# A change to a kernel

A Trainium2 kernel in raw Bass. Each change is traced through the code before it is run; then its result is given, and at the end why.

## The inputs

From the reference program:

~~~python
D_MODEL = 1024
BATCH = 1
SEQ = 1024
DEPTH = 2
ALPHA = (2 * DEPTH) ** 0.25
BETA = (8 * DEPTH) ** -0.25
N_EVEN = (DEPTH + 1) // 2
N_ODD = DEPTH // 2
CHUNK = 128
A_WIDTH = D_MODEL // 2
A_GROUPS = 4
A_GROUP_DIM = A_WIDTH // A_GROUPS
B_HEADS = 8
B_KV_HEADS = 2
B_HEAD_DIM = (D_MODEL // 2) // B_HEADS
CMP_STRIDE = 16
CMP_BLOCK = 2 * CMP_STRIDE
SEL_BLOCK = 64
N_SELECT = 16
WINDOW = 512
Q_BLOCK = 128
N_BUCKETS = 32
MAX_DISTANCE = 1024
CONV_WIDTH = 31
FFN_HIDDEN = ((8 * D_MODEL // 3 + 255) // 256) * 256
PROJ_WIDTH = 2 * A_WIDTH + B_HEADS * B_HEAD_DIM + 6 * B_KV_HEADS * B_HEAD_DIM + 3 * B_HEADS
NEG_INF = -1e30
FORCE = 1e9
kernel_name = "hybrid_gmlp_nsa_conformer_deepnorm"
~~~

The reference program's inputs, by name, type and shape:

~~~text
x: float32 [1, 1024, 1024]
rel_bias: float32 [32, 8]
hyb_w_in: float32 [1, 1024, 2328]
hyb_w_out: float32 [1, 1024, 1024]
gmlp_ln_g: float32 [1, 512]
gmlp_ln_b: float32 [1, 512]
gmlp_w_s: float32 [1, 4, 128, 128]
gmlp_b_s: float32 [1, 4, 128]
cmp_pe_k: float32 [1, 32, 64]
cmp_w1_k: float32 [1, 2048, 64]
cmp_w2_k: float32 [1, 64, 64]
cmp_pe_v: float32 [1, 32, 64]
cmp_w1_v: float32 [1, 2048, 64]
cmp_w2_v: float32 [1, 64, 64]
conv_w_in: float32 [1, 1024, 2048]
conv_b_in: float32 [1, 2048]
conv_dw_w: float32 [1, 31, 1024]
conv_dw_b: float32 [1, 1024]
conv_ln_g: float32 [1, 1024]
conv_ln_b: float32 [1, 1024]
conv_w_out: float32 [1, 1024, 1024]
conv_b_out: float32 [1, 1024]
ffn_w_gate: float32 [2, 1024, 2816]
ffn_w_up: float32 [2, 1024, 2816]
ffn_w_down: float32 [2, 2816, 1024]
norm_mix_g: float32 [2, 1024]
norm_mix_b: float32 [2, 1024]
norm_ffn_g: float32 [2, 1024]
norm_ffn_b: float32 [2, 1024]
~~~

## The kernel

This version passes the check below. Parts that the changes do not touch are left out, as marked.

~~~python
from contextlib import ExitStack
import numpy as np
import concourse.bass as bass
import concourse.mybir as mybir
from concourse.alu_op_type import AluOpType as ALU
F32 = mybir.dt.float32
F32R = mybir.dt.float32r
BF16 = mybir.dt.bfloat16
ACT = mybir.ActivationFunctionType
P = 128
D = 1024
SEQ = 1024
KT = D // P
TT = SEQ // P
HALF = 512
# ... lines 16 to 20 left out
HEADS = 8
KV_HEADS = 2
G = HEADS // KV_HEADS
# ... lines 24 to 27 left out
N_CMP = SEQ // CMP_STRIDE - 1
# ... lines 29 to 39 left out
FG = FT // 2
CONV_W = 31
PAD = CONV_W - 1
PE_TAPS = 7
DVE_TAPS = CONV_W - PE_TAPS
RING = 6
RAWS = 2
# ... lines 47 to 51 left out
class Chunk:
    def __init__(self, slot, raw, number, landed, before):
        self.slot, self.raw, self.number, self.landed, self.before = slot, raw, number, landed, before
        self.used = before + 1
class Stream:
    def __init__(self):
        self.count, self.uses, self.landed = 0, [0] * RING, [0] * RAWS
# ... lines 59 to 65 stand in the diff
            self.uses[slot] += 1
        return out
    def loop(self, slots, trips):
        first = self.take(slots)
        for _ in range(trips - 1):
            self.take(slots)
        per = len(slots)
        assert per % RAWS == 0 and len(set(slots)) == per
        def trip(n):
            return [Chunk(c.slot, c.raw, per * n + c.number, (16 * per // RAWS) * n + c.landed, n + c.before)
                    for c in first]
# ... lines 77 to 89 left out
    return r
GROUP_COUNT = {"w_out": KT // 2, "ffn0": FG, "conv_out": KT // 2, "ffn1": FG}
NORM_OF = {"w_out": 1, "ffn0": 2, "conv_out": 3, "ffn1": 4}
UNITS = [(i, kv) for kv in range(KV_HEADS) for i in range(TT)]
def window(i):
# ... lines 95 to 101 stand in the diff
        first = len(steps)
        steps += [(u, j * P, P, "sel", j) for j in range(i + 1)]
        k0, nk = window(i)
        steps += [(u, SEQ + j * P, P, "win", k0 // P + j) for j in range(nk // P)]
        steps.append((u, SEQ + WINDOW + P, min(N_CMP, 8 * i + 7), "cmp", 0))
        of.append((first, len(steps)))
    return steps, of
STEPS, STEPS_OF = key_tiles()
def attention_order():
    def softmax(u):
        out = []
        for g in range(G):
            out += [("logits", u, g)] + ([("norm", u, g - 1)] if g else [])
        return out + [("norm", u, G - 1)]
    order = softmax(0)
    for u in range(len(UNITS)):
        nxt = softmax(u + 1) if u + 1 < len(UNITS) else []
        first, last = STEPS_OF[u]
        m, n = 0, last - first
        for k in range(n):
            order.append(("step", u, first + k))
            to = min(len(nxt), -(-len(nxt) * (k + 1) // max(1, n - LEAD)))
# ... lines 124 to 128 left out
    return order + [("out", len(UNITS) - 1, 0)]
def build(nc, a):
    ring = plan()
    at, here = {}, [(nc.sbuf_base + 63) // 64 * 64]
    def sb(name, shape, dt=F32, offset=None):
        size = int(np.prod(shape[1:])) * (2 if dt == BF16 else 4)
        if offset is None:
            offset = here[0]
            here[0] += (size + 31) // 32 * 32
        assert offset + size <= nc.sbuf_usable_end, name
        at[name] = offset
        return nc.alloc_sbuf_tensor_at(name, shape, dt, offset=offset)
    resid = sb("resid", [P, TT, D])
    xt_hi = sb("xt_hi", [P, KT, SEQ], F32R)
    xt_lo = sb("xt_lo", [P, KT, SEQ], F32R)
    wt_hi = sb("wt_hi", [P, RING, D], F32R)
    wt_lo = sb("wt_lo", [P, RING, D], F32R)
    wt_raw = sb("wt_raw", [P, RAWS, D])
    ident = sb("ident", [P, P])
    ident_b = sb("ident_b", [P, P], BF16)
    ones_m = sb("ones_m", [P, P])
# ... lines 150 to 157 stand in the diff
    v_stats = sb("v_stats", [P, TT, 6])
    w2 = sb("w2", [P, 2, DH])
    pe_col = sb("pe_col", [P, 2, CMP_BLOCK])
    hid = sb("hid", [P, 2, 64])
    pe_bias = sb("pe_bias", [P, 2])
    row_ok = sb("row_ok", [P, 1])
    q_t = sb("q_t", [P, 4, SEQ])
    ks = sb("ks", [P, KV_HEADS, 2, SEQ], F32R)
    vg = sb("vg", [P, TT, VG])
    cr = sb("cr", [P, 2, SEQ])
    low = sb("low", [P, 2, G, 3])
    den = sb("den", [P, 2, G, 3])
    inv = sb("inv", [P, 2, G, 3])
    kc = sb("kc", [P, KV_HEADS, 64], F32R)
    vc = sb("vc", [64, KV_HEADS, DH])
    o = at["q_t"]
# ... lines 174 to 179 left out
    u_act = sb("u_act", [P, SEQ], F32, o + 10240)
    o = at["vg"]
# ... lines 182 to 184 left out
    rows = sb("rows", [40, P], F32, o + 5152)
    qs = sb("qs", [P, 2, 2, G, P], F32R, at["cr"])
    o = at["resid"]
    mix_a = sb("mix_a", [P, GROUPS, SEQ], F32, o)
    v_tok = sb("v_tok", [P, TT, A_WIDTH], F32, o + 16384)
# ... lines 190 to 199 stand in the diff
    gate_act = sb("gate_act", [P, SEQ], F32, misc + 16384)
    h_f = sb("h_f", [P, SEQ], F32, misc + 20480)
    ln_g = sb("ln_g", [P, D], F32, misc + 33792)
    ln_b = sb("ln_b", [P, D], F32, misc + 37888)
    acc = sb("acc", [P, KT, SEQ], F32, misc)
    taps = sb("taps", [P, KT, CONV_W], F32, misc + 32768)
# ... lines 206 to 212 stand in the diff
    tap_w = sb("tap_w", [P, CONV_W + 1], F32, at["wt_hi"] + 4 * D * 4 + 2 * PE_TAPS * P * 4)
    diag = sb("diag", [P, 2, PE_TAPS, P], F32, at["wt_hi"] + 4 * D * 4)
    ps = nc.alloc_psum_tensor("ps", [P, 8, HALF], F32)
    def sem(*names):
        made = [nc.alloc_semaphore(n) for n in names]
        return made if len(made) > 1 else made[0]
    def sems(name, keys):
        return {k: nc.alloc_semaphore(f"{name}_{k}") for k in keys}
    x_in, w_in, w_used = sems("x_in", range(TT)), sems("w_in", range(RAWS)), sems("w_used", range(RING))
    w_hi, w_lo = sem("w_hi", "w_lo")
# ... lines 223 to 229 stand in the diff
    vg_done, vg_out, feat_act, feat_dve = sem("vg_done", "vg_out", "feat_act", "feat_dve")
    u_mul, mix_done, mix_add, a_hi, a_lo, gates_ok = sem("u_mul", "mix_done", "mix_add", "a_hi", "a_lo", "gates_ok")
    cmp_done, cmp_act, cmp_dve = sem("cmp_done", "cmp_act", "cmp_dve")
    qs_ok, s_done, s_min, p_exp, p_norm = sem("qs_ok", "s_done", "s_min", "p_exp", "p_norm")
    pt_done, pt_copied, pv_done, o_hi, o_lo = sem("pt_done", "pt_copied", "pv_done", "o_hi", "o_lo")
    y_done, y_free = sems("y_done", GROUP_COUNT), sems("y_free", GROUP_COUNT)
    silu_done, h_prod, h_hi, h_lo = (sems(n, range(DEPTH)) for n in ("silu_done", "h_prod", "h_hi", "h_lo"))
    tap_in, tap_t, tap_ok, outb_in, outb_ok = sem("tap_in", "tap_t", "tap_ok", "outb_in", "outb_ok")
    glu_sig, glu_free, conv_v, pad_ok = sem("glu_sig", "glu_free", "conv_v", "pad_ok")
    diag_ok, part_done, part_added, tap_w_ok = sem("diag_ok", "part_done", "part_added", "tap_w_ok")
    mean_ok, cen, sq_ok, sq_used, var_sd, nrm, act_ok, act_hi, act_lo = sem(
        "mean_ok", "cen", "sq_ok", "sq_used", "var_sd", "nrm", "act_ok", "act_hi", "act_lo")
    out_done = sem("out_done")
# ... lines 243 to 246 left out
    def tile_cols(t):
        return slice(t * P, (t + 1) * P)
    def raw(c):
        return wt_raw[:, c.raw, :]
    def load_chunk(sp, c, pieces):
        if not (isinstance(c.number, int) and c.number <= RAWS):
            sp.wait_ge(w_lo, c.number - RAWS)
        for dst, src in pieces:
            sp.dma_start(dst, src).then_inc(w_in[c.raw], 16)
    def split_hi(act, c):
        act.wait_ge(w_in[c.raw], c.landed)
        if not (isinstance(c.before, int) and c.before == 0):
            act.wait_ge(w_used[c.slot], c.before)
        nc.scalar.copy(wt_hi[:, c.slot, :], raw(c)).then_inc(w_hi, 1)
    def split_lo(dve, c):
        dve.wait_ge(w_hi, c.number)
        nc.vector.tensor_tensor(wt_lo[:, c.slot, :], raw(c), wt_hi[:, c.slot, :], ALU.subtract).then_inc(w_lo, 1)
    def feature_product(pe, c, b):
        pe.wait_ge(w_lo, c.number)
        for k in range(KT):
            hi, lo = wt_hi[:, c.slot, tile_cols(k)], wt_lo[:, c.slot, tile_cols(k)]
            for n, (w, x) in enumerate(((hi, xt_hi), (hi, xt_lo), (lo, xt_hi))):
                for h in range(2):
                    last = nc.tensor.matmul(ps[:, b + h, :], w, x[:, k, h * HALF:(h + 1) * HALF],
                                            start=(k == 0 and n == 0), stop=(k == KT - 1 and n == 2))
        last.then_inc(w_used[c.slot], 1)
    def token_product(pe, name, cs, left, group, turn=False):
        pe.wait_ge(w_lo, cs[1].number)
        for t in range(TT):
            for h in range(2):
                q = 2 * t + h
                pe.wait_ge(y_free[name], 16 * group + (q + 1))
                cols_h = slice(h * HALF, (h + 1) * HALF)
                for j, c in enumerate(cs):
                    lh, ll = (x[:, tile_cols(t)] for x in left[j])
                    rh, rl = wt_hi[:, c.slot, cols_h], wt_lo[:, c.slot, cols_h]
# ... lines 283 to 288 left out
                if q < 15:
                    last.then_inc(y_done[name], 1)
            if turn and t >= 2:
                turn_tile(pe, NORM_OF[name], t - 2)
        if turn:
# ... lines 294 to 306 stand in the diff
            ins.then_inc(v_step, 1)
        steps_of_v[0] += len(made)
        dve.wait_ge(v_step, steps_of_v[0])
    def turn_tile(pe, event, t):
        if event == 0:
            pe.wait_ge(x_in[t], 16)
        else:
            pe.wait_ge(ln_done, TT * (event - 1) + t + 1)
        if t >= 2:
            pe.wait_ge(turned_lo, TT * event + t - 1)
        for k in range(KT):
            last = nc.tensor.transpose(ps[:, 2 * (t % 2) + k // 4, tile_cols(k % 4)], resid[:, t, tile_cols(k)], ident[:])
# ... lines 319 to 321 left out
    def turn_hi(act, event, t):
        act.wait_ge(turned, TT * event + t + 1)
        nc.scalar.copy(xt_hi[:, :, tile_cols(t)], turned_view(t)).then_inc(turned_hi, 1)
    def turn_lo(dve, event, t):
        dve.wait_ge(turned_hi, TT * event + t + 1)
        nc.vector.tensor_tensor(xt_lo[:, :, tile_cols(t)], turned_view(t), xt_hi[:, :, tile_cols(t)],
                                ALU.subtract).then_inc(turned_lo, 1)
    def scale_tile(act, t):
# ... lines 330 to 378 stand in the diff
        def par(dst, src):
            pool.dma_start(dst, src).then_inc(par_in, 16)
        par(ws[:], a["gmlp_w_s"].rearrange("g t s -> t g s"))
        par(rbias[:], a["rel_bias"])
        par(onehot[:], a["bucket_onehot"])
        for dst, name, n in ((gmlp_g[:], "gmlp_ln_g", A_WIDTH), (gmlp_b[:], "gmlp_ln_b", A_WIDTH),
                             (gmlp_bs[:], "gmlp_b_s", A_WIDTH)):
            src = bass.AP(a[name].tensor, 0, [[0, P], [1, n]])
            par(dst.rearrange("p g t -> p (g t)") if name == "gmlp_b_s" else dst, src)
        for kv, n in enumerate("kv"):
            for h in range(2):
                par(pe_row[kv * CMP_BLOCK:(kv + 1) * CMP_BLOCK, h * DH:(h + 1) * DH], a[f"cmp_pe_{n}"])
                par(w2[h * DH:(h + 1) * DH, kv, :], a[f"cmp_w2_{n}"])
        r = 0
        for n, k in (("conv_b_in", 2 * KT), ("conv_dw_b", KT)):
            par(rows[r:r + k, :], a[n].rearrange("(k p) -> k p", p=P))
            r += k
        par(rows[r:r + KT, :], a["conv_ln_g"].rearrange("(k p) -> k p", p=P))
        par(rows[r + KT:r + 2 * KT, :], a["conv_ln_b"].rearrange("(k p) -> k p", p=P))
    def norm_params(sp, name):
        layer, kind = divmod(NORM_OF[name] - 1, 2)
        for dst, n in ((ln_g, "g"), (ln_b, "b")):
            src = bass.AP(a[f"norm_{('mix', 'ffn')[kind]}_{n}"].tensor, layer * D, [[0, P], [1, D]])
            sp.dma_start(dst[:], src).then_inc(ln_in, 16)
    def ffn_loads(sp, layer):
        wg, wu, wd = (a[n][layer] for n in ("ffn_w_gate", "ffn_w_up", "ffn_w_down"))
        def columns(c, w, f):
            load_chunk(sp, c, [(raw(c).rearrange("p (k n) -> p k n", k=KT),
                                w[:, bass.ds(f * P, P)].rearrange("(k p) n -> p k n", p=P))])
        def down(c, f):
            load_chunk(sp, c, [(raw(c), wd[bass.ds(f * P, P), :])])
# ... lines 410 to 417 left out
        sp.wait_ge(ln_done, TT * (2 * layer + 1))
# ... lines 419 to 430 left out
    def sync_program(sp):
        def v_chunk(j):
            c, src = ring["v"][j], w_in_ap[2 * j * P:(2 * j + 2) * P, A_WIDTH:2 * A_WIDTH]
            load_chunk(sp, c, [(raw(c).rearrange("p (k n) -> p k n", k=2), src.rearrange("(k p) n -> p k n", p=P))])
        for t in range(TT):
            sp.dma_start(resid[:, t, :], a["x"][tile_cols(t), :]).then_inc(x_in[t], 16)
# ... lines 437 to 440 left out
        for j, c in enumerate(ring["vg"]):
            nk = min(3, KT - 3 * j)
            dst = raw(c)[:, 0:nk * VG].rearrange("p (k n) -> p k n", k=nk)
# ... lines 444 to 447 left out
        for n, (c, col) in enumerate(zip(ring["feat"], FEATURE_COLS)):
            load_chunk(sp, c, [(raw(c).rearrange("p (k n) -> p k n", k=KT),
                                w_in_ap[:, col:col + P].rearrange("(k p) n -> p k n", p=P))])
# ... lines 451 to 457 left out
        sp.wait_ge(a_lo, GROUPS)
        for h0 in (0, G):
            if h0:
                sp.wait_ge(cmp_done, 3)
# ... lines 462 to 476 stand in the diff
        with sp.Fori(0, KT // 2) as n:
            for j, c in enumerate(ring["conv_in"](n)):
                src = a["conv_w_in"][:, bass.ds((j % 2) * D + (2 * n + j // 2) * P, P)]
                load_chunk(sp, c, [(raw(c).rearrange("p (k n) -> p k n", k=KT), src.rearrange("(k p) n -> p k n", p=P))])
        for k, c in enumerate(ring["conv_out"]):
            load_chunk(sp, c, [(raw(c), a["conv_w_out"][tile_cols(k), :])])
        ffn_loads(sp, 1)
        for t in range(TT):
            sp.wait_ge(ln_done, 3 * TT + t + 1)
            sp.dma_start(a["out"][tile_cols(t), :], resid[:, t, :]).then_inc(out_done, 16)
        sp.wait_ge(out_done, 16 * TT)
    def ffn_pe(pe, layer):
        name = f"ffn{layer}"
        def gate(c, f):
            if not (isinstance(f, int) and f == 0):
                pe.wait_ge(silu_done[layer], f)
            feature_product(pe, c, 0)
        def up(c, f):
            if not (isinstance(f, int) and f == 0):
                pe.wait_ge(h_prod[layer], f)
            feature_product(pe, c, 2)
        def down(cs, group, turn=False):
            pe.wait_ge(h_lo[layer], 2 * group + 2)
            token_product(pe, name, cs, [(h_hi_t[:, j], h_lo_t[:, j]) for j in range(2)], group, turn)
# ... lines 501 to 514 left out
        down(ring[name + "_last"], FG - 1, turn=layer == 0)
    def attention_pe(pe):
        def logits(u, g, branch):
            i, kv = UNITS[u]
            piece = (u * G + g) * 2 + branch
# ... lines 520 to 522 left out
            if piece >= 2:
                pe.wait_ge(s_min, 3 * ((piece - 2) // 2) + (1 if branch == 0 else 3))
            qh, ql = qs[:, u % 2, 0, g, :], qs[:, u % 2, 1, g, :]
            k0, nk = (0, (i + 1) * P) if branch == 0 else window(i)
            for c0 in range(0, nk, HALF):
                n = min(HALF, nk - c0)
                out, keys = ps[:, b + c0 // HALF, 0:n], ks[:, kv, branch, k0 + c0:k0 + c0 + n]
# ... lines 530 to 539 left out
            last.then_inc(s_done, 1)
        def turn(s):
            u, col, n, _, _ = STEPS[s]
            if s == STEPS_OF[u][0]:
                pe.wait_ge(p_norm, G * (u + 1))
# ... lines 545 to 551 stand in the diff
        def values(s):
            u, _, n, branch, j = STEPS[s]
            _, kv = UNITS[u]
            copied(s)
            if s == STEPS_OF[u][0] and u >= 2:
                pe.wait_ge(o_lo, 2 * (u - 1))
# ... lines 558 to 560 left out
            nc.tensor.matmul(ps[half, 7, :], v, probs_t[s % BUFS][0:n], start=(s == STEPS_OF[u][0]),
                             stop=(s == STEPS_OF[u][1] - 1)).then_inc(pv_done, 1)
        for what, u, n in attention_order():
# ... lines 564 to 566 left out
            elif what == "step":
                turn(n)
                if n >= LAG:
                    values(n - LAG)
        for n in range(len(STEPS) - LAG, len(STEPS)):
            values(n)
    def tensor_program(pe):
# ... lines 574 to 577 left out
        for g in range(GROUPS):
            nc.tensor.transpose(ps[:, 4, tile_cols(g)], ws[:, g, :], ident[:]).then_inc(small_t, 1)
        nc.tensor.transpose(ps[:, 5, 0:40], rows[:], ident[0:40, 0:40]).then_inc(small_t, 1)
        nc.tensor.transpose(ps[:, 5, 64:128], pe_row[:], ident[0:64, 0:64]).then_inc(small_t, 1)
# ... lines 582 to 669 left out
        pe.wait_ge(o_lo, 2 * len(UNITS))
        pe.wait_ge(a_lo, GROUPS)
        def out_product(name):
            for n in range(GROUP_COUNT[name]):
                if name == "conv_out":
                    pe.wait_ge(act_lo, 2 * n + 2)
                token_product(pe, name, ring[name][2 * n:2 * n + 2],
                              [(xt_hi[:, k], xt_lo[:, k]) for k in (2 * n, 2 * n + 1)], n,
                              turn=n == GROUP_COUNT[name] - 1)
        pe.wait_ge(tap_in, 16)
        for k in range(KT):
            last = nc.tensor.transpose(ps[:, 0, k * 32:k * 32 + CONV_W], tap_rows[:, tile_cols(k)], ident[0:CONV_W, 0:CONV_W])
        last.then_inc(tap_t, 1)
        out_product("w_out")
        ffn_pe(pe, 0)
        conv = ring["conv_in"]
        def values_and_gates(T, c):
            if not (isinstance(T, int) and T == 0):
# ... lines 688 to 702 stand in the diff
            for h in range(2):
                ins = nc.tensor.matmul(ps[:, 6 + h, :], ones_m[:], acc[:, T:T + 1, h * HALF:(h + 1) * HALF]
                                       if isinstance(T, int) else acc[:, bass.ds(T, 1), h * HALF:(h + 1) * HALF],
                                       start=first, stop=last)
            if last:
                ins.then_inc(mean_ok, 1)
        def conv_trip(n):
            c = conv(n)
            for j in range(2):
                T = 2 * n + j
                values_and_gates(T, c[2 * j:2 * j + 2])
                if isinstance(T, int):
                    if T >= 1:
                        tap_products(T - 1, (j + 1) % 2)
                else:
                    mean_share(T - 2)
                    tap_products(T - 1, (j + 1) % 2)
        conv_trip(0)
        values_and_gates(2, conv(1)[0:2])
        mean_share(0, first=True)
        tap_products(1, 1)
        values_and_gates(3, conv(1)[2:4])
        mean_share(1)
# ... lines 726 to 733 stand in the diff
            for h in range(2):
                last = nc.tensor.matmul(ps[:, 2 + h, :], ones_m[:], square[:, k % 2, h * HALF:(h + 1) * HALF],
                                        start=(k == 0), stop=(k == KT - 1))
            last.then_inc(sq_used, 1)
        out_product("conv_out")
        ffn_pe(pe, 1)
    def ffn_act(act, layer):
        name = f"ffn{layer}"
        def silu(c, f):
            act.wait_ge(w_used[c.slot], c.used)
            if not (isinstance(f, int) and f == 0):
                act.wait_ge(h_prod[layer], f)
            nc.scalar.activation(gate_act[:], banks(0), ACT.Silu).then_inc(silu_done[layer], 1)
# ... lines 747 to 755 left out
        def trip(n, more):
# ... lines 757 to 764 left out
            if more:
# ... lines 766 to 772 left out
    def turned_probs(s):
        return ps[0:STEPS[s][2], 4 + s % BUFS, :].rearrange("p (g q) -> p g q", q=P)
    def unit_out(u):
        return ps[(u % 2) * DH:(u % 2 + 1) * DH, 7, :].rearrange("p (t r q) -> p r t q", r=2, q=P)
    def attention_act(act):
        for what, u, n in attention_order():
# ... lines 779 to 785 stand in the diff
                    nc.scalar.activation(part, part, ACT.Exp, bias=low[:, u % 2, n, b:b + 1], scale=-1.0,
                                         accum_out=den[:, u % 2, n, b:b + 1]).then_inc(p_exp, 1)
            elif what == "step":
                keys = STEPS[n][2]
                act.wait_ge(pt_done, n + 1)
                if n >= BUFS:
                    act.wait_ge(pv_done, n - BUFS + 1)
                nc.scalar.copy(probs_t[n % BUFS][0:keys], turned_probs(n)).then_inc(pt_copied, 1)
            elif what == "out":
                act.wait_ge(pv_done, STEPS_OF[u][1])
                out = unit_out(u)
                for r in range(2):
                    nc.scalar.copy(xt_hi[r * DH:(r + 1) * DH, 4 + 2 * kv:6 + 2 * kv, tile_cols(i)], out[:, r]).then_inc(o_hi, 1)
    def scalar_program(act):
        for t in range(TT):
            turn_hi(act, 0, t)
# ... lines 802 to 806 left out
        act.dma_start(a["bias_scratch"], bias_row[:].unsqueeze(1).broadcast_to([HEADS, P, BIAS_ROW])).then_inc(bias_out, 16)
# ... lines 808 to 816 left out
        nc.scalar.activation(v_rstd[:], v_mean[:, :, 1], ACT.Sqrt, bias=eps_c[:, 0:1]).then_inc(v_sd, 1)
# ... lines 818 to 840 left out
        for kv in range(2):
# ... lines 842 to 844 left out
            nc.scalar.activation(hid[:, kv, 0:N_CMP], ps[:, kv, 0:N_CMP], ACT.Gelu_apprx_tanh,
                                 bias=pe_bias[:, kv:kv + 1]).then_inc(cmp_act, 1)
# ... lines 847 to 853 left out
        def out_act(name, done, following):
            cs = ring[name]
            for k in range(KT):
                if done <= k < 6:
                    split_hi(act, cs[k])
                if name == "w_out":
                    act.wait_ge(x_in[k], 32)
# ... lines 861 to 867 stand in the diff
        for c in ring["conv_in"](0):
            split_hi(act, c)
        norm_act(act, "ffn0")
        def conv_trip(n, more):
            c, nxt = ring["conv_in"](n), ring["conv_in"](n + 1) if more else None
            for j in range(2):
                act.wait_ge(w_used[c[2 * j + 1].slot], c[2 * j + 1].used)
                if not (isinstance(n, int) and 2 * n + j == 0):
                    act.wait_ge(glu_free, 2 * n + j)
                act.nop()
                nc.scalar.activation(glu_g[:], banks(2), ACT.Sigmoid,
                                     bias=cols[:, bass.ds(2 * n + (KT + j), 1)]).then_inc(glu_sig, 1)
                if more:
# ... lines 881 to 887 left out
        for k in range(KT):
# ... lines 889 to 891 left out
            nc.scalar.activation(square[:, k % 2, :], acc[:, k, :], ACT.Square).then_inc(sq_ok, 1)
# ... lines 893 to 895 left out
        nc.scalar.activation(conv_rs[:], banks(2), ACT.Sqrt, bias=eps_c[:, 0:1]).then_inc(var_sd, 1)
        for k in range(KT):
            act.wait_ge(nrm, k + 1)
            nc.scalar.activation(acc[:, k, :], acc[:, k, :], ACT.Silu, scale=cols[:, 3 * KT + k:3 * KT + k + 1],
                                 bias=cols[:, 4 * KT + k:4 * KT + k + 1]).then_inc(act_ok, 1)
# ... lines 901 to 906 left out
    def ffn_dve(dve, layer):
        name = f"ffn{layer}"
        def prod(c, f):
# ... lines 910 to 913 left out
            nc.vector.tensor_tensor(h_f[:], banks(2), gate_act[:], ALU.mult).then_inc(h_prod[layer], 1)
        def lo(f, j):
            dve.wait_ge(h_hi[layer], f + 1)
            nc.vector.tensor_tensor(h_lo_t[:, j, :], h_f[:], h_hi_t[:, j, :], ALU.subtract).then_inc(h_lo[layer], 1)
        dve.sem_inc(y_free[name], 4)
# ... lines 919 to 924 left out
        def trip(n, more):
# ... lines 926 to 928 left out
            for q in range(16):
                add_bank(dve, name, c[2], n, q)
# ... lines 931 to 934 left out
            if more:
# ... lines 936 to 943 left out
    def attention_dve(dve):
        for what, u, n in attention_order():
            i, kv = UNITS[u]
            par = u % 2
            if what == "logits":
                g, h = n, kv * G + n
                k0, nk = window(i)
                nc_ = min(N_CMP, 8 * i + 7)
                if g == 0 and u >= 2:
# ... lines 953 to 959 stand in the diff
                    dve.wait_ge(s_done, piece + 1)
                    s = banks(b)
                    todo = [(1, pr[:, 0:(i + 1) * P], s[:, 0:(i + 1) * P], nbias[:, h, SEQ - (i + 1) * P:SEQ])]
                    if branch:
                        c0 = SEQ - P - P * i + CMP_BLOCK - 1
                        todo = [(2, pr[:, WIN0:WIN0 + nk], s[:, 0:nk], nbias[:, h, SEQ - nk:SEQ]),
                                (0, pr[:, CMP0:CMP0 + nc_], s[:, HALF + P:HALF + P + nc_],
                                 nbias[:, h, c0:c0 + CMP_STRIDE * (nc_ - 1) + 1:CMP_STRIDE])]
                    for col, out, logit, bias in todo:
                        nc.vector.tensor_tensor_reduce(out, logit, bias, 1.0, 3.0e38, ALU.add, ALU.min,
                                                       low[:, par, g, col:col + 1]).then_inc(s_min, 1)
            elif what == "norm":
                g, h = n, kv * G + n
                k0, nk = window(i)
                nc_ = min(N_CMP, 8 * i + 7)
                r = inv[:, par, g, :]
                dve.wait_ge(p_exp, 3 * (u * G + g) + 3)
                v_wait(dve, nc.vector.reciprocal(r, den[:, par, g, :]))
                if u == 0 and g == 0:
                    dve.wait_ge(gates_ok, 1)
# ... lines 980 to 986 stand in the diff
            elif what == "out":
                out = unit_out(u)
                for r in range(2):
                    dve.wait_ge(o_hi, 2 * u + 2)
                    to = (slice(r * DH, (r + 1) * DH), slice(4 + 2 * kv, 6 + 2 * kv), tile_cols(i))
                    nc.vector.tensor_tensor(xt_lo[to], out[:, r], xt_hi[to], ALU.subtract).then_inc(o_lo, 1)
    def vector_program(dve):
# ... lines 994 to 1003 left out
        for n, src in enumerate((ps[0:HEADS, 6, 0:third], ps[0:HEADS, 7, 0:third], ps[0:HEADS, 5, P:P + third])):
            nc.vector.tensor_scalar(bias_row[:, n * third:(n + 1) * third], src, -1.0, None, ALU.mult).then_inc(small_c, 1)
        for c in ring["vg"][:2]:
            split_lo(dve, c)
        for t in range(TT):
            dve.wait_ge(v_gelu, t + 1)
            v_wait(dve, nc.vector.bn_stats(v_stats[:, t, :], v_tok[:, t, :]))
            nc.vector.bn_aggr(v_mean[:, t, :], v_stats[:, t, :]).then_inc(v_mv, 1)
# ... lines 1012 to 1014 left out
        v_wait(dve, nc.vector.reciprocal(v_rstd[:], v_rstd[:]))
        dve.wait_ge(bias_out, 16)
        for t in range(TT):
# ... lines 1018 to 1023 left out
            v_wait(dve, nc.vector.tensor_scalar(x, x, v_mean[:, t, 0:1], v_rstd[:, t:t + 1], ALU.subtract, ALU.mult))
            v_wait(dve, nc.vector.tensor_tensor(x, x, gmlp_g[:], ALU.mult))
            nc.vector.tensor_tensor(x, x, gmlp_b[:], ALU.add).then_inc(v_norm, 1)
# ... lines 1027 to 1030 left out
        for g in range(GROUPS):
            for h in range(2):
                n = 2 * g + h
                dve.wait_ge(mix_done, n + 1)
                nc.vector.tensor_tensor(mix_a[:, g, h * HALF:(h + 1) * HALF].rearrange("p (m t) -> p m t", t=P),
                                        ps[:, 4 + n % 4, :].rearrange("p (m t) -> p m t", t=P),
                                        gmlp_bs[:, g:g + 1, :].broadcast_to([P, 4, P]), ALU.add).then_inc(mix_add, 1)
        for n in range(2, F_Q):
            dve.wait_ge(feat_act, n + 1)
            if n < F_U:
                for kv in range(KV_HEADS):
                    last = nc.vector.tensor_tensor(ks[DH:P, kv, n - 2, :], banks(2 * (n % 2))[kv * DH:(kv + 1) * DH, :],
                                                   ks[0:DH, kv, n - 2, :], ALU.subtract)
                last.then_inc(feat_dve, 1)
            else:
# ... lines 1046 to 1048 left out
                nc.vector.tensor_tensor(x, x, u_act[:], ALU.mult).then_inc(u_mul, 1)
            if n + 6 < len(feat):
                split_lo(dve, feat[n + 6])
        for g in range(GROUPS):
            dve.wait_ge(a_hi, g + 1)
            nc.vector.tensor_tensor(xt_lo[:, g, :], mix_a[:, g, :], xt_hi[:, g, :], ALU.subtract).then_inc(a_lo, 1)
        for kv in range(KV_HEADS):
            dve.wait_ge(cmp_act, 5 + kv)
            nc.vector.tensor_tensor(kc[DH:P, kv, :], ps[kv * DH:(kv + 1) * DH, 4, 0:64], kc[0:DH, kv, :],
                                    ALU.subtract).then_inc(cmp_dve, 1)
# ... lines 1059 to 1062 left out
        nc.vector.tensor_copy(taps[:], ps[:, 0, 0:KT * 32].rearrange("p (k j) -> p k j", j=32)[:, :, 0:CONV_W]).then_inc(tap_ok, 1)
        def out_dve(name, done, following, added=0):
            cs = ring[name]
            if name == "w_out":
                dve.sem_inc(y_free[name], 4)
            for c in cs[done:2]:
                split_lo(dve, c)
            for t in range(TT):
                if name == "w_out":
                    dve.wait_ge(scaled, t + 1)
                for q in range(max(added, 2 * t), 2 * t + 2):
                    add_bank(dve, name, cs[1], 0, q)
                if max(2, done) <= t + 2 < 6:
                    split_lo(dve, cs[t + 2])
            for n in (1, 2):
                for c in (cs[6:] if n == 1 else following[:2]):
                    split_lo(dve, c)
                for q in range(16):
                    add_bank(dve, name, cs[2 * n + 1], n, q)
            for c in following[2:]:
                split_lo(dve, c)
            norm_dve(dve, name, cs[7])
        out_dve("w_out", 0, ring["ffn0_first"])
        ffn_dve(dve, 0)
        for c in ring["conv_in"](0):
# ... lines 1088 to 1100 stand in the diff
                                    ALU.add).then_inc(part_added, 1)
        def conv_trip(n, more):
            c, nxt = ring["conv_in"](n), ring["conv_in"](n + 1) if more else None
            for j in range(2):
                dve.wait_ge(glu_sig, 2 * n + (j + 1))
                if not (isinstance(n, int) and n == 0):
                    dve.wait_ge(part_done, 2 * n + (j - 1))
                nc.vector.scalar_tensor_tensor(out=conv_x[:, j, PAD:], in0=banks(0),
                                               scalar=cols[:, bass.ds(2 * n + j, 1)], in1=glu_g[:],
                                               op0=ALU.add, op1=ALU.mult).then_inc(glu_free, 1)
                if more:
                    split_lo(dve, nxt[2 * j])
                    split_lo(dve, nxt[2 * j + 1])
                nc.vector.tensor_copy(tap_w[:, 0:CONV_W].unsqueeze(1), taps[:, bass.ds(2 * n + j, 1), :]).then_inc(tap_w_ok, 1)
# ... lines 1115 to 1123 stand in the diff
            conv_trip(n, True)
        conv_trip(KT // 2 - 1, False)
        add_part(KT - 1, 1)
        dve.wait_ge(mean_ok, 1)
        for k in range(KT):
            nc.vector.tensor_tensor(acc[:, k, :], acc[:, k, :], banks(6), ALU.subtract).then_inc(cen, 1)
# ... lines 1130 to 1132 left out
        dve.sem_inc(y_free["conv_out"], 4)
        dve.wait_ge(outb_ok, TT)
        dve.wait_ge(var_sd, 1)
        v_wait(dve, nc.vector.reciprocal(conv_rs[:], conv_rs[:]))
        added = 0
        for k in range(KT + 1):
            if k < KT:
                nc.vector.tensor_tensor(acc[:, k, :], acc[:, k, :], conv_rs[:], ALU.mult).then_inc(nrm, 1)
            if k:
                dve.wait_ge(act_hi, k)
                nc.vector.tensor_tensor(xt_lo[:, k - 1, :], acc[:, k - 1, :], xt_hi[:, k - 1, :], ALU.subtract).then_inc(act_lo, 1)
            if k >= 3:
                for _ in range(2):
                    add_bank(dve, "conv_out", ring["conv_out"][1], 0, added)
# ... lines 1147 to 1149 left out
        norm_dve(dve, "ffn1", ring["ffn1_last"][1], turn=False)
    def pool_program(pool):
# ... lines 1152 to 1156 left out
        g_wait(nc.gpsimd.memset(ident[:], 0.0))
# ... lines 1158 to 1160 left out
        nc.gpsimd.memset(eps_c[:], EPS).then_inc(const_ok, 1)
        pool.wait_ge(const_ok, 2)
        load_small(pool)
        g_wait(nc.gpsimd.tensor_copy(ident_b[:], ident[:]))
# ... lines 1165 to 1175 left out
        def causal(kv):
            pool.wait_ge(nb_in[kv], 16)
            x = nbias[:, kv * G:(kv + 1) * G, SEQ - P:]
            nc.gpsimd.affine_select(out=x, in_=x, compare_op=ALU.is_ge, fill=BIG, base=0,
                                    pattern=[[0, G], [-1, P]], channel_multiplier=1).then_inc(nb_ok, 1)
# ... lines 1181 to 1184 left out
        for u, (i, kv) in enumerate(UNITS):
            if u >= 2:
                pool.wait_ge(s_done, 2 * G * (u - 1))
            for r in range(2):
                src = q_t[r * DH:(r + 1) * DH, 2 * kv:2 * kv + 2, tile_cols(i)]
# ... lines 1190 to 1192 left out
                for half in range(2):
                    ins = nc.gpsimd.tensor_tensor(dst[half * DH:(half + 1) * DH, 1, r], src,
                                                  dst[r * DH:(r + 1) * DH, 0, r], ALU.subtract)
# ... lines 1196 to 1202 left out
        pool.wait_ge(ln_done, 2 * TT)
        nc.gpsimd.memset(conv_x[:, 0, 0:PAD], 0.0).then_inc(pad_ok, 1)
        pool.wait_ge(pad_ok, 1)
        nc.gpsimd.memset(conv_x[:, 1, 0:PAD], 0.0).then_inc(pad_ok, 1)
        pool.wait_ge(pad_ok, 2)
        g_wait(nc.gpsimd.memset(ones_m[:], 1.0 / D))
# ... lines 1209 to 1216 stand in the diff
            pool.wait_ge(w_used[c.slot], c.used)
        diagonals(0)
        diagonals(1)
        pool.wait_ge(outb_in, 16)
        for t in range(TT):
# ... lines 1222 to 1228 stand in the diff
        def _(sp):
            sync_program(sp)
        @block.scalar
        def _(act):
            scalar_program(act)
# ... lines 1234 to 1242 left out
def bucket_onehot():
    n = np.maximum(np.arange(SEQ - 1, SEQ - 1 - BIAS_ROW, -1), 0)
# ... lines 1245 to 1266 left out
~~~

## The check

Each version is built for the chip and then run in the instruction-level simulator with its race detector on. The run must end, and the outputs must be finite and agree with the reference within bounds. A version can fail by a data race, a semaphore race, a deadlock, NaN or inf, wrong values, a read of memory that it has not written, or a refusal by the build. The simulator fills memory that was never written with NaN and refuses most reads of bytes that still belong to an earlier tile.

## Change 1, to the kernel above

~~~diff
--- before.py
+++ after.py
@@ -59,7 +59,7 @@
     def take(self, slots, dmas=1):
         out = []
         for slot in slots:
-            raw = self.count % RAWS
+            raw = (self.count + 1) % RAWS
             self.landed[raw] += 16 * dmas
             self.count += 1
             out.append(Chunk(slot, raw, self.count, self.landed[raw], self.uses[slot]))
@@ -95,7 +95,7 @@
     return max(0, i - WINDOW // P) * P, min(WINDOW // P + 1, i + 1) * P
 LAG = 2
 BUFS = LAG + 1
-LEAD = 2
+LEAD = 3
 def key_tiles():
     steps, of = [], []
     for u, (i, _) in enumerate(UNITS):
@@ -150,8 +150,9 @@
     far_mask = sb("far_mask", [P, P], BF16)
     cols = sb("cols", [P, 40])
     eps_c = sb("eps_c", [P, 1])
-    stats = sb("stats", [P, 2, 6])
-    mv = sb("mv", [P, 2, 2])
+    sums = sb("sums", [P, 2, 2])
+    neg_mean = sb("neg_mean", [P, 2])
+    sq_sum = sb("sq_sum", [P, 2])
     rstd = sb("rstd", [P, 2])
     v_mean = sb("v_mean", [P, TT, 2])
     v_rstd = sb("v_rstd", [P, TT])
@@ -190,10 +191,11 @@
     w1 = sb("w1", [P, 2, CMP_BLOCK, DH], F32, o + 16384)
     nbias = sb("nbias", [P, HEADS, SEQ], F32, o)
     WIN0, CMP0 = SEQ, SEQ + WINDOW + P
-    probs = sb("probs", [P, 2, G, CMP0 + 64], F32, at["wt_hi"])
+    probs_o = sb("probs", [P, 2, G, CMP0 + 64], F32, at["wt_hi"] + G * P * 4)
+    probs = [probs_o[:, (u + 1) % 2] for u in range(2)]
     assert all((u - i) % 2 == 0 for u, (i, _) in enumerate(UNITS))
-    probs_t = [sb("probs_t0", [P, G, P]), sb("probs_t1", [P, G, P], F32, at["wt_hi"] + 2 * G * (CMP0 + 64) * 4),
-               probs[:, 0, :, SEQ - P:SEQ]]
+    probs_t = [sb("probs_t0", [P, G, P]), sb("probs_t1", [P, G, P], F32, at["wt_hi"]),
+               probs[0][:, :, SEQ - P:SEQ]]
     misc = at["q_t"]
     h_hi_t = sb("h_hi_t", [P, 2, SEQ], F32R, misc)
     h_lo_t = sb("h_lo_t", [P, 2, SEQ], F32R, misc + 8192)
@@ -206,7 +208,7 @@
     conv_x = sb("conv_x", [P, 2, PAD + SEQ], F32, misc + 33792)
     glu_g = sb("glu_g", [P, SEQ], F32, misc + 42240)
     out_b = sb("out_b", [P, D], F32, misc + 46336)
-    tap_rows = sb("tap_rows", [CONV_W, D], F32, misc + 46336)
+    tap_rows = sb("tap_rows", [CONV_W, D], F32, misc + 45056)
     square = sb("square", [P, 2, SEQ], F32, misc + 42240)
     conv_rs = sb("conv_rs", [P, SEQ], F32, misc + 33792)
     tap_sum = sb("tap_sum", [P, 2, SEQ], F32, at["wt_lo"] + 4 * D * 4)
@@ -223,7 +225,7 @@
     par_in, const_ok, small_t, small_c, ws_ok = sem("par_in", "const_ok", "small_t", "small_c", "ws_ok")
     bias_out, nb_ok, w1_in = sem("bias_out", "nb_ok", "w1_in")
     nb_in = sems("nb_in", range(KV_HEADS))
-    ln_in, ln_mv, ln_sd, ln_done = sem("ln_in", "ln_mv", "ln_sd", "ln_done")
+    ln_in, ln_mean, ln_sq, ln_sd, ln_done = sem("ln_in", "ln_mean", "ln_sq", "ln_sd", "ln_done")
     turned, turned_hi, turned_lo, scaled = sem("turned", "turned_hi", "turned_lo", "scaled")
     v_step, g_step = sem("v_step", "g_step")
     v_done, v_gelu, v_mv, v_sd, v_norm = sem("v_done", "v_gelu", "v_mv", "v_sd", "v_norm")
@@ -294,13 +296,17 @@
             turn_tile(pe, NORM_OF[name], TT - 2)
             turn_tile(pe, NORM_OF[name], TT - 1)
             pe.wait_ge(turned_lo, TT * (NORM_OF[name] + 1))
-    def add_bank(dve, name, c, group, q):
+    def add_bank(dve, name, c, group, q, total=None):
         if q < 15:
             dve.wait_ge(y_done[name], 15 * group + (q + 1))
         else:
             dve.wait_ge(w_used[c.slot], c.used)
         r = resid[:, q // 2, (q % 2) * HALF:(q % 2 + 1) * HALF]
-        nc.vector.tensor_tensor(r, r, ps[:, 4 + q % 4, :], ALU.add).then_inc(y_free[name], 1)
+        if total is None:
+            nc.vector.tensor_tensor(r, r, ps[:, 4 + q % 4, :], ALU.add).then_inc(y_free[name], 1)
+        else:
+            nc.vector.tensor_tensor_reduce(r, r, ps[:, 4 + q % 4, :], 1.0, 0.0, ALU.add, ALU.add,
+                                           total).then_inc(y_free[name], 1)
     steps_of_v = [0]
     def v_wait(dve, *made):
         for ins in made:
@@ -330,49 +336,43 @@
         nc.scalar.mul(resid[:, t, :], resid[:, t, :], ALPHA).then_inc(scaled, 1)
     def norm_act(act, name, turn=True):
         e = NORM_OF[name]
-        for t in range(TT + 1):
+        for t in range(TT + 2):
             if t < TT:
-                b = t % 2
-                act.wait_ge(ln_mv, TT * (e - 1) + t + 1)
+                b, n = t % 2, TT * (e - 1) + t
+                act.wait_ge(ln_mean, n + 1)
                 if t >= 2:
-                    act.wait_ge(ln_done, TT * (e - 1) + t - 1)
-                nc.scalar.activation(rstd[:, b:b + 1], mv[:, b, 1:2], ACT.Sqrt, bias=eps_c[:, 0:1]).then_inc(ln_sd, 1)
-            if t and turn:
-                turn_hi(act, e, t - 1)
-                scale_tile(act, t - 1)
+                    act.wait_ge(ln_done, n - 1)
+                nc.scalar.activation(gate_act[:], resid[:, t, :], ACT.Square, bias=neg_mean[:, b:b + 1],
+                                     accum_out=sq_sum[:, b:b + 1]).then_inc(ln_sq, 1)
+                act.wait_ge(ln_sq, n + 1)
+                nc.scalar.activation(rstd[:, b:b + 1], sq_sum[:, b:b + 1], ACT.Sqrt, bias=eps_c[:, 0:1],
+                                     scale=1.0 / D).then_inc(ln_sd, 1)
+            if t >= 2 and turn:
+                turn_hi(act, e, t - 2)
+                scale_tile(act, t - 2)
     def norm_dve(dve, name, c, turn=True):
         e = NORM_OF[name]
         for t in range(TT + 2):
             if t < TT:
-                x, m = resid[:, t, :], mv[:, t % 2, :]
-                add_bank(dve, name, c, GROUP_COUNT[name] - 1, 2 * t)
-                add_bank(dve, name, c, GROUP_COUNT[name] - 1, 2 * t + 1)
+                b = t % 2
+                for h in range(2):
+                    add_bank(dve, name, c, GROUP_COUNT[name] - 1, 2 * t + h, sums[:, b, h:h + 1])
                 dve.wait_ge(y_free[name], 4 + 16 * (GROUP_COUNT[name] - 1) + 2 * t + 2)
-                nc.vector.bn_stats(stats[:, 0, :], x[:, 0:HALF]).then_inc(v_step, 1)
-                nc.vector.bn_stats(stats[:, 1, :], x[:, HALF:D]).then_inc(v_step, 1)
+                nc.vector.tensor_scalar(neg_mean[:, b:b + 1], sums[:, b, 0:1], sums[:, b, 1:2], -1.0 / D,
+                                        ALU.add, ALU.mult).then_inc(ln_mean, 1)
+            if 1 <= t <= TT:
+                b, x, n = (t - 1) % 2, resid[:, t - 1, :], TT * (e - 1) + t - 1
+                if t == 1:
+                    dve.wait_ge(ln_in, 32 * e)
+                dve.wait_ge(ln_sd, n + 1)
+                nc.vector.reciprocal(rstd[:, b:b + 1], rstd[:, b:b + 1]).then_inc(v_step, 1)
+                dve.wait_ge(ln_mean, n + 1)
+                nc.vector.scalar_tensor_tensor(out=x, in0=x, scalar=neg_mean[:, b:b + 1], in1=ln_g[:],
+                                               op0=ALU.add, op1=ALU.mult).then_inc(v_step, 1)
                 steps_of_v[0] += 2
-                stats_at = steps_of_v[0]
-            if 1 <= t <= TT:
-                b = (t - 1) % 2
-                dve.wait_ge(ln_sd, TT * (e - 1) + t)
-                nc.vector.reciprocal(rstd[:, b:b + 1], rstd[:, b:b + 1]).then_inc(v_step, 1)
-                steps_of_v[0] += 1
-                root_at = steps_of_v[0]
-            if t < TT:
-                dve.wait_ge(v_step, stats_at)
-                nc.vector.bn_aggr(m, stats[:]).then_inc(ln_mv, 1)
-            if 1 <= t <= TT:
-                y = resid[:, t - 1, :]
-                dve.wait_ge(v_step, root_at)
-                nc.vector.scalar_tensor_tensor(out=y, in0=y, scalar=rstd[:, b:b + 1], in1=ln_b[:],
+                dve.wait_ge(v_step, steps_of_v[0])
+                nc.vector.scalar_tensor_tensor(out=x, in0=x, scalar=rstd[:, b:b + 1], in1=ln_b[:],
                                                op0=ALU.mult, op1=ALU.add).then_inc(ln_done, 1)
-            if t < TT:
-                if t == 0:
-                    dve.wait_ge(ln_in, 32 * e)
-                dve.wait_ge(ln_mv, TT * (e - 1) + t + 1)
-                nc.vector.scalar_tensor_tensor(out=x, in0=x, scalar=m[:, 0:1], in1=ln_g[:],
-                                               op0=ALU.subtract, op1=ALU.mult).then_inc(v_step, 1)
-                steps_of_v[0] += 1
             if t >= 2 and turn:
                 turn_lo(dve, e, t - 2)
     def load_small(pool):
@@ -462,15 +462,17 @@
             src = bass.AP(a["bias_scratch"].tensor, h0 * P * BIAS_ROW + P - 1,
                           [[BIAS_ROW - 1, P], [P * BIAS_ROW, G], [1, SEQ]])
             sp.dma_start(nbias[:, h0:h0 + G, :], src).then_inc(nb_in[h0 // G], 16)
-        sp.wait_ge(o_lo, 2 * len(UNITS))
-        sp.wait_ge(pv_done, len(STEPS))
-        sp.wait_ge(p_norm, G * len(UNITS))
+        sp.wait_ge(s_min, 3 * G * len(UNITS))
+        sp.dma_start(tap_rows[:], a["conv_dw_w"]).then_inc(tap_in, 16)
+        for k in range(TT):
+            sp.dma_start(resid[:, k, :], a["x"][tile_cols(k), :]).then_inc(x_in[k], 16)
+        sp.wait_ge(pt_done, STEPS_OF[-2][1])
         for k, c in enumerate(ring["w_out"]):
+            if k == 1:
+                sp.wait_ge(pv_done, len(STEPS))
             load_chunk(sp, c, [(raw(c), w_out_ap[tile_cols(k), :])])
-            sp.dma_start(resid[:, k, :], a["x"][tile_cols(k), :]).then_inc(x_in[k], 16)
             if k == 1:
                 norm_params(sp, "w_out")
-                sp.dma_start(tap_rows[:], a["conv_dw_w"]).then_inc(tap_in, 16)
         sp.wait_ge(tap_ok, 1)
         sp.dma_start(out_b[:], bass.AP(a["conv_b_out"].tensor, 0, [[0, P], [1, D]])).then_inc(outb_in, 16)
         ffn_loads(sp, 0)
@@ -545,7 +547,7 @@
             if s >= BUFS:
                 copied(s - BUFS)
             for g in range(G):
-                last = nc.tensor.transpose(ps[0:n, 4 + s % BUFS, tile_cols(g)], probs[:, u % 2, g, col:col + n], ident[:])
+                last = nc.tensor.transpose(ps[0:n, 4 + s % BUFS, tile_cols(g)], probs[u % 2][:, g, col:col + n], ident[:])
             last.then_inc(pt_done, 1)
         def copied(s):
             pe.wait_ge(pt_copied, s + 1)
@@ -688,15 +690,18 @@
                 pe.wait_ge(glu_free, T)
             feature_product(pe, c[0], 0)
             feature_product(pe, c[1], 2)
-        def tap_products(T, m):
+        def tap_products(T, m, count=PE_TAPS):
             if not (isinstance(T, int) and T == 0):
                 pe.wait_ge(part_added, T)
             pe.wait_ge(diag_ok, T + 1)
             pe.wait_ge(glu_free, T + 1)
-            for j in range(PE_TAPS):
+            for j in range(count):
+                if j == PE_TAPS:
+                    pe.wait_ge(diag_ok, KT + 1)
+                place = diag[:, (m + j // PE_TAPS) % 2, j % PE_TAPS, :]
                 for h in range(2):
-                    last = nc.tensor.matmul(ps[:, 4 + h, :], diag[:, m, j, :], conv_x[:, m, h * HALF + j:(h + 1) * HALF + j],
-                                            start=(j == 0), stop=(j == PE_TAPS - 1))
+                    last = nc.tensor.matmul(ps[:, 4 + h, :], place, conv_x[:, m, h * HALF + j:(h + 1) * HALF + j],
+                                            start=(j == 0), stop=(j == count - 1))
             last.then_inc(part_done, 1)
         def mean_share(T, first=False, last=False):
             pe.wait_ge(part_added, T + 1)
@@ -726,8 +731,8 @@
         tap_products(2, 0)
         with pe.Fori(2, KT // 2) as n:
             conv_trip(n)
+        tap_products(KT - 1, 1, 2 * PE_TAPS)
         mean_share(KT - 2)
-        tap_products(KT - 1, 1)
         mean_share(KT - 1, last=True)
         for k in range(KT):
             pe.wait_ge(sq_ok, k + 1)
@@ -779,7 +784,7 @@
             i, kv = UNITS[u]
             if what == "logits":
                 k0, nk = window(i)
-                pr = probs[:, u % 2, n]
+                pr = probs[u % 2][:, n]
                 for b, part in ((1, pr[:, 0:(i + 1) * P]), (2, pr[:, WIN0:WIN0 + nk]),
                                 (0, pr[:, CMP0:CMP0 + min(N_CMP, 8 * i + 7)])):
                     act.wait_ge(s_min, 3 * (u * G + n) + {1: 1, 2: 2, 0: 3}[b])
@@ -861,7 +866,7 @@
                     scale_tile(act, k)
             for c in cs[6:] + following:
                 split_hi(act, c)
-        act.wait_ge(pt_done, len(STEPS))
+        act.wait_ge(pv_done, len(STEPS))
         out_act("w_out", 0, ring["ffn0_first"])
         norm_act(act, "w_out")
         ffn_act(act, 0)
@@ -953,7 +958,7 @@
                     dve.wait_ge(pt_done, STEPS_OF[u - 2][1])
                 if i == 0 and g == 0:
                     dve.wait_ge(nb_ok, kv + 1)
-                pr = probs[:, par, g]
+                pr = probs[par][:, g]
                 for branch in range(2):
                     piece = (u * G + g) * 2 + branch
                     b = 2 * (piece % 2)
@@ -980,7 +985,7 @@
                 v_wait(dve, nc.vector.tensor_tensor(r, r, vg[:, i, 2 * P + 3 * h:2 * P + 3 * h + 3], ALU.mult))
                 if i == 0:
                     v_wait(dve, nc.vector.tensor_tensor(r[:, 0:1], r[:, 0:1], row_ok[:], ALU.mult))
-                pr = probs[:, par, g]
+                pr = probs[par][:, g]
                 for col, part in ((1, pr[:, 0:(i + 1) * P]), (2, pr[:, WIN0:WIN0 + nk]), (0, pr[:, CMP0:CMP0 + nc_])):
                     last = nc.vector.tensor_scalar(part, part, r[:, col:col + 1], None, ALU.mult)
                 last.then_inc(p_norm, 1)
@@ -1088,13 +1093,13 @@
             split_lo(dve, c)
         norm_dve(dve, "ffn0", ring["ffn0_last"][1])
         dve.wait_ge(pad_ok, 2)
-        def tap(n, m, j):
+        def tap(n, m, j, first):
             out, x, w = tap_sum[:, m, :], conv_x[:, m, j:j + SEQ], tap_w[:, j:j + 1]
-            if j == PE_TAPS:
+            if j == first:
                 nc.vector.tensor_scalar(out, x, w, tap_w[:, CONV_W:], ALU.mult, ALU.add).then_inc(conv_v, 1)
             else:
                 nc.vector.scalar_tensor_tensor(out=out, in0=x, scalar=w, in1=out, op0=ALU.mult, op1=ALU.add).then_inc(conv_v, 1)
-            dve.wait_ge(conv_v, 2 * DVE_TAPS * n + (DVE_TAPS * m + j - PE_TAPS + 1))
+            dve.wait_ge(conv_v, 2 * DVE_TAPS * n + (DVE_TAPS * m + j - first + 1))
         def add_part(T, m):
             dve.wait_ge(part_done, T + 1)
             nc.vector.tensor_tensor(acc[:, bass.ds(T, 1), :], tap_sum[:, m:m + 1, :], banks(4).unsqueeze(1),
@@ -1115,9 +1120,10 @@
                 nc.vector.tensor_copy(tap_w[:, CONV_W:], cols[:, bass.ds(2 * n + (2 * KT + j), 1)]).then_inc(tap_w_ok, 1)
                 dve.wait_ge(tap_w_ok, 4 * n + (2 * j + 2))
                 dve.wait_ge(glu_free, 2 * n + (j + 1))
-                for m in range(PE_TAPS, CONV_W):
-                    tap(n, j, m)
-                    if m == PE_TAPS + 8 and not (isinstance(n, int) and 2 * n + j == 0):
+                first = PE_TAPS if more or j == 0 else 2 * PE_TAPS
+                for m in range(first, CONV_W):
+                    tap(n, j, m, first)
+                    if m == first + 8 and not (isinstance(n, int) and 2 * n + j == 0):
                         add_part(2 * n + (j - 1), 1 - j)
         conv_trip(0, True)
         with dve.Fori(1, KT // 2 - 1) as n:
@@ -1209,8 +1215,9 @@
         def diagonals(T):
             if T >= 2:
                 pool.wait_ge(part_done, T - 1)
+            tap0 = 0 if T < KT else PE_TAPS
             nc.gpsimd.tensor_tensor(diag[:, T % 2], ident[:].unsqueeze(1).broadcast_to([P, PE_TAPS, P]),
-                                    taps[:, T, 0:PE_TAPS].unsqueeze(2).broadcast_to([P, PE_TAPS, P]),
+                                    taps[:, min(T, KT - 1), tap0:tap0 + PE_TAPS].unsqueeze(2).broadcast_to([P, PE_TAPS, P]),
                                     ALU.mult).then_inc(diag_ok, 1)
             pool.wait_ge(diag_ok, T + 1)
         for c in ring["ffn0_last"]:
@@ -1222,7 +1229,7 @@
             pool.wait_ge(scaled, 2 * TT + t + 1)
             nc.gpsimd.tensor_tensor(resid[:, t, :], resid[:, t, :], out_b[:], ALU.add).then_inc(outb_ok, 1)
             pool.wait_ge(outb_ok, t + 1)
-        for T in range(2, KT):
+        for T in range(2, KT + 1):
             diagonals(T)
     with nc.Block() as block:
         @block.sync
~~~

### Trace

1. Hunks in order.
- `take`: raw parity flips; touches `wt_raw`, `w_in`.
- `LEAD` 2→3: interleaving in `attention_order`.
- `stats`, `mv` become `sums`, `neg_mean`, `sq_sum`.
- `probs` moves up by 2048 bytes with halves swapped; `probs_t[1]` goes to the start of `wt_hi`; `probs_t[2]` lies in `probs[0]`.
- `tap_rows` moves from misc+46336 to misc+45056.
- `ln_mv` becomes `ln_mean`, `ln_sq`.
- `add_bank` gains `total`; `norm_act`, `norm_dve` are rewritten and use `gate_act` as scratch.
- `sync_program`: `tap_rows`, `resid` and `w_out` loads go out earlier.
- `tap_products` gains `count`; the last tile takes 14 PE taps; `tap` gains `first`; `diagonals(8)` is added.
- `scalar_program` waits `pv_done` in place of `pt_done`.

2. Raw parity. Chunk numbers 1, 2, 3 now use raw 1, 0, 1. `landed` is counted per raw, and `load_chunk` waits `w_lo >= number - 2`, which is the previous user of the same raw under either parity. In `loop`, `per % RAWS == 0` keeps raw fixed per position. Self-consistent.

3. Layout of `probs`. CMP0 = 1024+512+128 = 1664, so a row is 1728 floats = 6912 bytes and one half is 27648. From the start of `wt_hi`: `probs_t[1]` 0–2048, `probs[1]` 2048–29696, `probs[0]` 29696–57344. `wt_hi`+`wt_lo`+`wt_raw` = 24576+24576+8192 = 57344. It fits exactly. `probs_t[2]` takes columns 896–1023 of `probs[0]`, used by even u, hence even i ≤ 6, whose "sel" part ends at 7·128 = 896. No overlap.

Unit 0 now writes over `wt_lo` and `wt_raw` first. Its first write waits `s_done`, and those logits need the q features, the last users of the ring. The DVE ran the last `split_lo` after `w_hi`, and the PE's feature products wait for its `w_lo`. The old weights are dead.

4. Early `w_out` load. Does chunk 0 overwrite live bytes? Raw 0 is 49152–53248 and raw 1 is 53248–57344. Both lie inside `probs[0]` (g=2 is 43520–50432, g=3 is 50432–57344). The piece of `probs_t[2]` for g=3 is at 50432+3584 = 54016–54528, in raw 1 only; for g=2 it is 47104–47616, outside both. So chunk 0 must be in raw 0. `plan` is left out, but its users give counts: v 4 (two k-tiles each), vg 3 (`min(3, KT - 3 * j)`), features 12 (two compressed, two for `ks`, four u, four q). That makes 19 takes, so `w_out[0]` gets (19+1)%2 = 0. The flip serves this.

`sp.wait_ge(pt_done, STEPS_OF[-2][1])` means unit 14, the last user of `probs[0]`, is fully transposed; unit 15 reads `probs[1]`. Chunk 1, raw 1, waits `pv_done` = `len(STEPS)`, after the last read of `probs_t[2]`. That closes the question.

5. The waits removed there. `p_norm` is implied: `turn` waits it before each unit's transposes. `o_lo` guards `xt_lo`, and PE still has `pe.wait_ge(o_lo, 2 * len(UNITS))`. `norm_params` at k=1 writes over `vg` after all `pv_done`. Act's first `split_hi` now waits `pv_done`, which covers reads of `probs_t[1]` in slot 0; the old `pt_done` would not. Transposes precede via `pt_copied`.

6. `resid` and `tap_rows` loads wait `s_min` = 3·4·16 = 192, every bias add. `nbias` fills `resid` (32768 bytes) and its last reads are those adds. `tap_rows`: `q_t` 16384 + `ks` 16384 + `vg` 8·280·4 = 8960 puts `cr` at 41728–49920 (VG = 256+24 from its indices), with `low`, `den`, `inv` from 49920. The new range 45056–49152 is inside `qs`, read by logits already finished. The old range to 50432 would have hit `low` and `den`, still live. `glu_g` (42240–46336) is written only after the tap transposes. Safe.

7. `LEAD` = 3. Units have n = 3 at least (i=0), so `max(1, 0)` = 1 and all softmax items land at k=0, as before. For i=1, n=5 and the divisor is 2. PE, Act and DVE walk the same list. DVE rewriting `probs` for u waits `pt_done` of u-2, whose steps are earlier in the list; `values` lags two steps and needs only earlier items. The placing of "out" is partly left out, but its `pv_done` need falls at the next unit's second step, which this change does not move relative to the steps. No cycle.

8. Norm arithmetic. `tensor_tensor_reduce(..., 1.0, 0.0, ALU.add, ALU.add, total)` has the argument form of the attention call. One input is PSUM, which the Trainium skill's PSUM page allows (at most one). `neg_mean` = (s0+s1)·(-1/D), a pointer and an immediate. Square with that bias sums (x-mean)²; Sqrt with `scale=1.0 / D` and the eps bias gives the deviation. Then (x-mean)·g·rstd + b. Equivalent.

9. Norm hazards, tile t with b = t%2. The wait `y_free` 4+16(GC-1)+2t+2 covers both sums before `neg_mean` reads them; the Vector page warns that the DRAIN after every DVE op does not make such a read safe, and this semaphore does. Rewriting `sums[b]` at t=2: `neg_mean` of t=0 finished by `ln_mean >= n+1` at t=1. Rewriting `neg_mean[b]`: Square(t-2) finished via `ln_sd`, the DVE reader via `v_step`. `rstd` and `sq_sum`: Act waits `ln_done >= n-1`, which is tile t-2. In-place x is written only after `ln_sd`, hence after Square read it. `ln_in` is waited at t=1, before the first `ln_g` read.

10. `gate_act` at misc+16384 overlaps `ks` and `acc[:, 4]`. Norm w_out: attention is over. Norm conv_out: the last `acc` readers feed `act_hi`/`act_lo`, PE waits `act_lo` 8, its products gate DVE's adds, and `ln_mean` follows. Successive Squares are separated by `act.wait_ge(ln_sq, n + 1)`. FFN readers finished earlier. Clean.

11. Norm deadlock? PE after product t waits `ln_done` for t-2, made in DVE iteration t-1, which needs product t-1 and `ln_sd`(t-2). Act at t-2 first did `turn_hi(t-5)` in its preceding trip, already turned. DVE iteration t-2 waits `turned_hi(t-4)`, from Act's trip t-2 and PE's turn after product t-2. First tile: t=0 has no turn. Last: both loops run to trip 9, `turn_hi(7)` and `turn_lo(7)`. All release.

12. Conv tail. T=7, m=1: j 0–6 use `diag[1]`, j 7–13 use `diag[0]`. `diagonals(8)` waits `part_done` 7, so tile 6 has left `diag[0]`, writes the diagonals of `taps[:, 7, 7:14]` there and raises `diag_ok` to 9; PE waits 9 at j=7. DVE starts at 14 for n=3, j=1; the conv_v count is 144+24+(j-13), matching the increments. `add_part(6)` falls at tap 22, inside 14–30, and needs `part_done` 7, issued in the last Fori trip. PE's T=7 products wait `part_added` 7, so banks 4–5 are free; `mean_share(6)` and `(7)` follow, in banks 6–7. Later weight writes to slot 4 already had to respect `diag[1]`, whose bytes 3584–4096 lie in it.

13. Space: three 32-byte blocks replace 64+32 bytes, equal. AP indexing of `probs[u % 2][:, g, ...]` keeps shape [P, n].

14. Weighing: no fault survives. The riskiest access is the early DMA of `w_out[0]` into raw 0, closed by `sp.wait_ge(pt_done, STEPS_OF[-2][1])` with the flipped parity; the residual risk is the unseen `plan`. Forecast: it passes.

Verdict before the run: it passes the check (chance of passing: 85 in 100).

### Result

The version passed the check.

## Why change 1 passed

A near version failed with a data race:

~~~text
RaceCondition: Single-core race (core 0)
WRITE(tap_rows_112) without proper synchronization with prior op READ(low_77) which is Activation instruction #408, but this WRITE is only synchronized with Activation instructions through #405. The current op is SDMA packets on HWDGE queue of SP (qSPDynamicHW) engines 0 (#36 on engine 0).
Prior Instruction I-1389 : ACT Activation wait:S[s_min]>=190 out=[dt.float32@probs_98_set+5184:[[13824, 128], [1, 1024]], dt.float32@den_78_set+22:[[24, 128], [1, 1]]] in=[dt.float32@probs_98_set+5184:[[13824, 128], [1, 1024]], dt.float32@low_77_set+22:[[24, 128], [1, 1]], -1, 0] func=ActivationFunctionType.Exp  update:S[p_exp]++1
[cut]
~~~

From that version to this one:

~~~diff
--- before.py
+++ after.py
@@ -60,5 +60,5 @@
         out = []
         for slot in slots:
-            raw = self.count % RAWS
+            raw = (self.count + 1) % RAWS
             self.landed[raw] += 16 * dmas
             self.count += 1
@@ -209,5 +209,5 @@
     glu_g = sb("glu_g", [P, SEQ], F32, misc + 42240)
     out_b = sb("out_b", [P, D], F32, misc + 46336)
-    tap_rows = sb("tap_rows", [CONV_W, D], F32, misc + 46336)
+    tap_rows = sb("tap_rows", [CONV_W, D], F32, misc + 45056)
     square = sb("square", [P, 2, SEQ], F32, misc + 42240)
     conv_rs = sb("conv_rs", [P, SEQ], F32, misc + 33792)
~~~

The weak spot is the early load of `tap_rows`, which now waits only `sp.wait_ge(s_min, 3 * G * len(UNITS))`, that is 192. This shows that the DVE finished every bias add. It does not show that ACT finished the Exps that follow, which read `low` and write `den`.

With `vg` at 8960 bytes, `cr` spans 41728–49920 from `misc`, `low` 49920–50016 and `den` 50016–50112. The line `misc + 45056` puts `tap_rows` at 45056–49152. That is wholly inside `qs`, whose logits are finished once the count is 192.

The near version has `misc + 46336`, so its range is 46336–50432 and covers both. Its message names that pair: `WRITE(tap_rows_112)` against `READ(low_77)` in an Exp waiting `s_min>=190`. 190 = 3·(15·4+3)+1 is the last unit's last head, and element 22 of `low` lies at byte 50008. ACT was synchronised only through #405, and the read is #408.

The deciding rule is the one in the message: a DMA write must be ordered after each prior reader of its bytes. The addresses come from the code.

The trace in hindsight. The forecast was right. Step 6 decided it: it placed `low` and `den` from 49920 and saw that the old range to 50432 "would have hit `low` and `den`, still live", which is the near version's race.

Recounted: 192 bias adds, 45056 + 4096 = 49152, conv count 144 + 24 + (j - 13), and equal 96-byte blocks in step 13.

Step 4 counted its 19 takes from the users of the unseen `plan`; step 6 inferred VG = 280, whose definition is left out; step 7 partly guessed where "out" falls. The pass settles, for the simulator, the doubts about the early loads, the norm's semaphores and the 14-tap last tile. The chip run is not run.

To carry over. When a DMA load is moved earlier behind one engine's semaphore, compute the destination's byte range against every overlapping buffer, and check that the semaphore covers the last reader of each, including readers on another engine that run after that count is reached.
